# A change to a kernel

A Trainium2 kernel in raw Bass. Each change is traced through the code before it is run; then its result is given, and at the end why.

## The inputs

From the reference program:

~~~python
D_MODEL = 1024
BATCH = 1
SEQ = 1024
DEPTH = 1
DEC_BATCH = 1
DEC_SEQ = 64
PAST_LEN = 512
CHUNK = 64
Q_BLOCK = 128
D_LRU = 1024
N_LRU_HEADS = 8
LRU_HEAD = D_LRU // N_LRU_HEADS
CONV_W = 4
LRU_C = 8.0
N_HEADS = 8
N_KV_HEADS = 2
HEAD_DIM = 128
GROUP = N_HEADS // N_KV_HEADS
D_ATT = N_HEADS * HEAD_DIM
KV_DIM = N_KV_HEADS * HEAD_DIM
N_IDX_HEADS = 8
IDX_DIM = 64
TOPK_MAX = 256
D_MIX = D_LRU + D_ATT
IN_SPLITS = (D_LRU, D_LRU, D_ATT, KV_DIM, KV_DIM, D_ATT, N_IDX_HEADS * IDX_DIM, IDX_DIM, N_IDX_HEADS)
IN_OFFSETS = (1024, 2048, 3072, 3328, 3584, 4608, 5120, 5184)
D_IN = 5192
EPS = 1e-6
kernel_name = "hybrid_rglru_dsa_stream_step"
_drawn_inputs = setup_inputs
def setup_inputs(seed: int = 0) -> dict:
    key = jax.random.key(seed)
    ks = jax.random.split(key, 24)
    f32 = jnp.float32
    nrm = lambda k, s, sc: jax.random.normal(k, s, f32) * sc
    u = jax.random.uniform(ks[20], (DEPTH, D_LRU), f32, 0.9, 0.999)
    p = u ** (1.0 / LRU_C)
    lru_lambda = jnp.log(p) - jnp.log1p(-p)
    return {
        "x_prompt": nrm(ks[0], (BATCH, SEQ, D_MODEL), 1.0),
        "x_sample": nrm(ks[1], (DEC_BATCH, DEC_SEQ, D_MODEL), 1.0),
        "c_prompt": nrm(ks[2], (BATCH, D_MODEL), 1.0),
        "c_sample": nrm(ks[3], (DEC_BATCH, D_MODEL), 1.0),
        "cache_k": nrm(ks[4], (DEPTH, DEC_BATCH, PAST_LEN, N_KV_HEADS, HEAD_DIM), 1.0),
        "cache_v": nrm(ks[5], (DEPTH, DEC_BATCH, PAST_LEN, N_KV_HEADS, HEAD_DIM), 1.0),
        "cache_idx_k": nrm(ks[6], (DEPTH, DEC_BATCH, PAST_LEN, IDX_DIM), 1.0),
        "state_lru_h": nrm(ks[7], (DEPTH, DEC_BATCH, D_LRU), 0.5),
        "state_conv": nrm(ks[8], (DEPTH, DEC_BATCH, CONV_W - 1, D_LRU), 1.0),
        "w_mod": nrm(ks[9], (DEPTH, D_MODEL, 3 * D_MODEL), 0.5 * D_MODEL ** -0.5),
        "b_mod": nrm(ks[10], (DEPTH, 3 * D_MODEL), 0.02),
        "g_norm": 1.0 + nrm(ks[11], (DEPTH, D_MODEL), 0.02),
        "w_in": nrm(ks[12], (DEPTH, D_MODEL, D_IN), D_MODEL ** -0.5),
        "conv_w": nrm(ks[13], (DEPTH, CONV_W, D_LRU), CONV_W ** -0.5),
        "conv_b": nrm(ks[14], (DEPTH, D_LRU), 0.02),
        "w_r": nrm(ks[15], (DEPTH, N_LRU_HEADS, LRU_HEAD, LRU_HEAD), LRU_HEAD ** -0.5),
        "b_r": nrm(ks[16], (DEPTH, N_LRU_HEADS, LRU_HEAD), 0.02),
        "w_i": nrm(ks[17], (DEPTH, N_LRU_HEADS, LRU_HEAD, LRU_HEAD), LRU_HEAD ** -0.5),
        "b_i": nrm(ks[18], (DEPTH, N_LRU_HEADS, LRU_HEAD), 0.02),
        "lru_lambda": lru_lambda,
        "g_a": 1.0 + nrm(ks[19], (DEPTH, D_LRU), 0.02),
        "g_b": 1.0 + nrm(ks[21], (DEPTH, D_ATT), 0.02),
        "w_out": nrm(ks[22], (DEPTH, D_MIX, D_MODEL), D_MIX ** -0.5),
        "g_final": 1.0 + nrm(ks[23], (D_MODEL,), 0.02),
    }
def setup_inputs(seed=0):
    import zlib
    import numpy as np
    out = dict(_drawn_inputs(seed))
    spreads = {}
    factors = {'g_norm': 2.771, 'b_r': 8.0, 'b_i': 7.042, 'g_a': 8.0, 'g_b': 8.0, 'g_final': 2.902}
    for name, (base, spread) in spreads.items():
        noise = np.random.default_rng([zlib.crc32(name.encode()), seed]).standard_normal(out[name].shape)
        drawn = base * np.exp(spread * noise) if base else spread * noise
        out[name] = __import__('jax').numpy.asarray(drawn.astype(out[name].dtype))
    for name, factor in factors.items():
        out[name] = (out[name] * factor).astype(out[name].dtype)
    return out
~~~

## The kernel

This version passes the check below. Parts that the changes do not touch are left out, as marked.

~~~python
import concourse.bass as bass
import concourse.mybir as mybir
import numpy as np
from concourse.alu_op_type import AluOpType as ALU
F32 = mybir.dt.float32
F32R = mybir.dt.float32r
BF16 = mybir.dt.bfloat16
ACT = mybir.ActivationFunctionType
AX = mybir.AxisListType
P = 128
D = 1024
KT = D // P
# ... lines 13 to 15 left out
TP = S0 + T_SAMPLE
NCH = 3
CH = TP // NCH
CHUNK = 64
PAST = 512
NKEY = T_PROMPT + PAST + T_SAMPLE
NH, NKV, GROUP = 8, 2, 4
# ... lines 23 to 25 left out
NEG = -3.4028234663852886e38
TAKEN = -3.0e38
BIAS = -1.0e30
SM_SCALE = P ** -0.5
IW_SCALE = (NH * IDX) ** -0.5
NT = 9
ROUND_ONE_TILES = (7, 6, 5, 4, 3, 2)
# ... lines 33 to 35 left out
J_IQ, J_Q, J_K, J_V, J_LRU, J_ZB, J_END = 1, 5, 13, 15, 17, 33, 41
S_LRU, S_ZB = 17, 49
SETS_PER_STEP = 4
def tile_at(i):
    return (i * P, P) if i < NT - 1 else (S0, T_SAMPLE)
def keys_of(i):
    return (0, P * (i + 1)) if i < NT - 1 else (T_PROMPT, PAST + T_SAMPLE)
def pieces_of(i):
    n = keys_of(i)[1]
    if n <= 512:
        return [(0, n)]
    return [(0, n // 2), (n // 2, n - n // 2)]
def score_at(i):
    if i == NT - 1:
        return sum(P * (t + 1) for t in range(2, 8))
    return sum(P * (t + 1) for t in range(2, i))
def bias_at(i):
    return sum(P * (t + 1) for t in range(min(i, NT - 1)))
# ... lines 54 to 60 stand in the diff
    k0, n = keys_of(i)
    return [(k0 + P * t, min(P, n - P * t)) for t in range((n + P - 1) // P)]
OUT_ORDER = [(0, 0), (1, 0), (2, 0), (3, 0), (0, 1), (1, 1)]
# ... lines 64 to 69 stand in the diff
def attention_order():
    steps = [("head", u) for u in range(GROUP)] + [("turn", 0)]
# ... lines 72 to 74 left out
        for _ in range(min(n, INSIDE * KT - fills)):
# ... lines 76 to 80 left out
    for a, (i, g) in enumerate(PASSES):
        kts = len(key_tiles(i))
        more = a + 1 < len(PASSES)
        heads = [("head", u) for u in range(GROUP * (a + 1), GROUP * (a + 2))] if more else []
        at_once = -(-GROUP // max(1, kts - 3))
        for t in range(kts):
# ... lines 87 to 100 left out
            heads = heads[at_once:]
# ... lines 102 to 108 left out
MOD_CH = 2 * D // MOD_CHUNKS
EARLY_TILES = (0, 1, 2, 3)
# ... lines 111 to 120 stand in the diff
        return nc.alloc_semaphore(name)
    base = (nc.sbuf_base + 31) // 32 * 32
    def at(name, shape, dt, off):
# ... lines 124 to 132 left out
        def take(self, name, shape, dt):
            t = at(name, shape, dt, self.end)
            self.end += nbytes(shape, dt)
            assert self.end <= nc.sbuf_usable_end, (name, self.end)
            return t
    keep = Zone(base)
# ... lines 139 to 148 left out
    soft = keep.take("soft", [P, 4, KT], F32)
    ssq = keep.take("ssq", [P, 3, NT], F32)
    norm_v = keep.take("norm_v", [P, NT], F32)
    norm_q = keep.take("norm_q", [P, NT], F32)
    norm_t = keep.take("norm_t", [P, NT], F32)
    rstd = keep.take("rstd", [P, 3, NT], F32)
    iw = keep.take("iw", [P, NT, NH], F32)
    best = keep.take("best", [P, 7, 8], F32)
    held = soft[:, 0, 0:1]
    lasts = keep.take("lasts", [P, 8, 8], F32)
    lasts_t = keep.take("lasts_t", [64, P], F32)
    hsq = keep.take("hsq", [P, TP], F32)
    zone_scores = keep.end
    scores = keep.take("scores", [P, SCORES], F32)
    zone_h = keep.end
    zh = Zone(zone_h)
    h_hi = zh.take("h_hi", [P, KT, TP], F32R)
    h_lo = zh.take("h_lo", [P, KT, TP], F32R)
# ... lines 167 to 174 left out
    w_hi = zw.take("w_hi", [P, 2, KT, P], F32R)
    w_lo = zw.take("w_lo", [P, 2, KT, P], F32R)
    zone_s = zw.end
    zs = Zone(zone_s)
    stage = zs.take("stage", [P, 2, TP], F32)
# ... lines 180 to 187 left out
    ik_lo = z.take("ik_lo", [P, NKEY], F32R)
# ... lines 189 to 194 stand in the diff
    conv_hi = z.take("conv_hi", [P, TP], F32R)
# ... lines 196 to 200 left out
    mult = z.take("mult", [P, TP], F32)
# ... lines 202 to 210 left out
    k_hi = zx.take("k_hi", [P, NKV, NKEY], F32R)
    k_lo = zx.take("k_lo", [P, NKV, NKEY], F32R)
# ... lines 213 to 216 left out
    k_raw = z.take("k_raw", [P, NKV, NKEY], F32)
# ... lines 218 to 221 left out
    q_raw = z.take("q_raw", [P, NH, P], F32)
    pt_lo = z.take("pt_lo", [P, 2, 512], F32R)
    q_hi = z.take("q_hi", [P, NH, P], F32R)
    q_lo = z.take("q_lo", [P, NH, P], F32R)
    diag_b = z.take("diag_b", [P, 4, P], F32)
    zone_bias = z.end
    bias = z.take("bias", [P, BIASES], BF16)
# ... lines 229 to 233 left out
    probs_a = z.take("probs_a", [P, 4, D], F32)
    diag_a = z.take("diag_a", [P, 4, P], F32)
    probs_c = at("probs_c", [P, 8, 2 * P], F32, zone_scores)
    probs_b = at("probs_b", [P, 4, D], F32, zone_wsplit)
    z = Zone(zone_h)
    woa_hi = z.take("woa_hi", [P, KT, D], F32R)
    woa_lo = z.take("woa_lo", [P, KT, D], F32R)
    zone_pt = z.end
    pt_hi = z.take("pt_hi", [P, 2, 512], F32R)
    small = z.take("small", [P, 4, 8], F32)
    wo_raw = at("wo_raw", [P, 2, D], F32, zone_w)
    z = Zone(zone_x)
    wob_hi = z.take("wob_hi", [P, KT, D], F32R)
    wob_lo = z.take("wob_lo", [P, KT, D], F32R)
# ... lines 248 to 258 left out
    ps = nc.alloc_psum_tensor("ps", [P, 8, 512], F32)
# ... lines 260 to 266 left out
    def f32(ap):
        return ap.bitcast(F32)
# ... lines 269 to 279 left out
    w_lo_done = sem("w_lo_done")
    set_ready = sem("set_ready")
    set_read = sem("set_read")
# ... lines 283 to 309 left out
    iq_done = sem("iq_done")
    iw_done = sem("iw_done")
    ik_out = sem("ik_out")
# ... lines 313 to 318 stand in the diff
    kv_t = sem("kv_t")
# ... lines 320 to 349 left out
    ck_t = sem("ck_t")
# ... lines 351 to 356 stand in the diff
    bias_done = sem("bias_done")
    q_in = [sem(f"q_in{i}") for i in range(2)]
    q_hi_done = sem("q_hi_done")
    q_lo_done = sem("q_lo_done")
    zb_in = [sem(f"zb_in{i}") for i in range(2)]
    qk_ready = sem("qk_ready")
    logits = sem("logits")
    max_neg = sem("max_neg")
    exp_done = sem("exp_done")
# ... lines 366 to 378 left out
    wo_in = [sem(f"wo_in{i}") for i in range(2)]
    wo_hi_done = sem("wo_hi_done")
# ... lines 381 to 397 left out
    def split3(k, w_part_hi, w_part_lo, x_hi, x_lo, out, first, last):
        nc.tensor.matmul(out, w_part_hi, x_hi, start=first, stop=False)
        nc.tensor.matmul(out, w_part_hi, x_lo, start=False, stop=False)
        return nc.tensor.matmul(out, w_part_lo, x_hi, start=False, stop=last)
    block = nc.Block()
    with block:
        @block.sync
        def _(sp):
# ... lines 406 to 477 left out
                    sp.dma_start(kv_dst[m - 1][1], kv_rows[0:T_SAMPLE, (m - 1) % 2, 8, :]).then_inc(kv_out[(m - 1) % 2], 16)
# ... lines 479 to 485 stand in the diff
            sp.dma_start(kv_dst[3][0], kv_rows[:, 1, 0:8, :]).then_inc(kv_out[1], 16)
# ... lines 487 to 548 left out
            def load_wo(k):
                if k < 2:
                    sp.wait_ge(w_lo_done, J_END)
                elif k < KT + 2:
                    sp.wait_ge(wo_lo_done, k - 1)
                else:
                    sp.wait_ge(wob_lo_done, k - KT - 1)
                sp.dma_start(wo_raw[:, k % 2, :], w_out[k]).then_inc(wo_in[k % 2], 16)
            def load_q(p_):
                i, g = PASSES[p_]
# ... lines 559 to 564 stand in the diff
                    sp.wait_ge(q_lo_done, p_ - 1)
                heads = slice(GROUP * g, GROUP * (g + 1))
                sp.dma_start(q_raw[:, heads, 0:rows_],
                             q_s[heads, :, t0:t0 + rows_].rearrange("h p t -> p h t")).then_inc(q_in[g], 16)
            def load_zb(p_):
# ... lines 570 to 576 left out
                heads = slice(GROUP * g, GROUP * (g + 1))
# ... lines 578 to 593 left out
            for p_, (i, g) in enumerate(PASSES):
# ... lines 595 to 602 stand in the diff
                if p_ + 2 < len(PASSES):
# ... lines 604 to 649 left out
        def _(pool):
# ... lines 651 to 657 left out
            def split_w(j, slot, width=P):
                pool.wait_ge(w_hi_done, j + 1)
                pool.tensor_tensor(w_lo[:, slot, :, 0:width], w_raw[:, slot, :, 0:width],
                                   f32(w_hi[:, slot, :, 0:width]), ALU.subtract).then_inc(w_lo_done, 1)
            split_w(0, 0, 72)
            split_w(1, 1)
            for k in POOL_LOW:
                pool.wait_ge(h_hi_done, k + 1)
# ... lines 666 to 672 stand in the diff
                split_w(j, j % 2)
            def split_gates(i):
                pool.wait_ge(gw_hi_done, i + 1)
                pool.tensor_tensor(gw_lo[:, :, :], gw_raw[:, :, :], f32(gw_hi[:, :, :]), ALU.subtract).then_inc(gw_lo_done, 1)
# ... lines 677 to 699 left out
            def scale_zb(m):
                slot = (J_ZB + m) % 2
# ... lines 702 to 707 stand in the diff
            square_hidden(7)
            for m in range(1, KT):
# ... lines 710 to 712 left out
                if m == 3:
                    pool.wait_ge(v_hi_done, 2)
                    pool.tensor_tensor(v_lo[:, 0:12, :], v_raw[:, 0:12, :], f32(v_hi[:, 0:12, :]),
                                       ALU.subtract).then_inc(v_lo_done, 1)
                    pool.tensor_tensor(v_lo[0:T_SAMPLE, 12, :], v_raw[0:T_SAMPLE, 12, :],
# ... lines 718 to 737 stand in the diff
                if kind == "head":
# ... lines 739 to 747 stand in the diff
                elif kind == "out":
                    t0, r = tile_at(PASSES[n][0])
                    pool.wait_ge(o_sq_done, n + 1)
                    pool.tensor_tensor(o_sq[:, 0:2 * r], o_sq[:, 0:2 * r], o_sq[:, 2 * r:4 * r], ALU.add).then_inc(osum, 1)
# ... lines 752 to 758 left out
        def _(act):
# ... lines 760 to 769 left out
            def root(n, rows_=P, cols=slice(0, NT)):
                act.wait_ge(rs_step, 6 * n + 1)
                nc.scalar.activation(norm_q[0:rows_, cols], norm_v[0:rows_, cols], ACT.Sqrt).then_inc(rs_sqrt, 1)
# ... lines 773 to 793 left out
            def split_w(slot, loads, s_before=None, width=P):
                act.wait_ge(w_landed[slot], loads * 16)
                if s_before is not None:
                    act.wait_ge(set_ready, s_before)
                nc.scalar.activation(w_hi[:, slot, :, 0:width], w_raw[:, slot, :, 0:width], ACT.Copy).then_inc(w_hi_done, 1)
# ... lines 799 to 803 left out
            def read_set(s, dst, func, m=P, bias=None):
                for c in range(NCH):
                    act.wait_ge(set_ready, s * 3 + (c + 1))
                    b = 3 * (read_set.parity) + c
                    d = dst[0:m, CH * c:CH * (c + 1)]
                    if bias is None:
                        x = nc.scalar.activation(d, ps[0:m, b, 0:CH], func)
                    else:
                        x = nc.scalar.activation(d, ps[0:m, b, 0:CH], func, bias=bias)
                    x.then_inc(set_read, 1)
                read_set.parity = 1 - read_set.parity
# ... lines 815 to 823 left out
            for m in range(4):
# ... lines 825 to 827 left out
                if m >= 2:
                    act.wait_ge(iq_done, 4 * (m - 1))
                read_set(j, stage[:, j % 2, :], ACT.Copy)
                split_w(j % 2, (j + 2) // 2 + 1, 3 * j + 3)
            for u, (i, h, p_) in enumerate(INDEX_UNITS):
# ... lines 833 to 858 stand in the diff
                nc.scalar.activation(kv_rows[:, slot, 0:4, :], ps[:, 6, :].rearrange("p (t w) -> p t w", w=P),
                                     ACT.Copy).then_inc(kv_read, 1)
# ... lines 861 to 936 left out
            def read_zb(m, s):
                slot = (J_ZB + m) % 2
                act.wait_ge(staged[slot], 16 * (m // 2) + 80)
                read_set(s, stage[:, slot, :], ACT.Silu)
# ... lines 941 to 948 stand in the diff
                if m == 3:
                    act.wait_ge(v_in, 48)
                    nc.scalar.activation(v_hi[:, 0:12, :], v_raw[:, 0:12, :], ACT.Copy).then_inc(v_hi_done, 1)
                    nc.scalar.activation(v_hi[0:T_SAMPLE, 12, :], v_raw[0:T_SAMPLE, 12, :], ACT.Copy).then_inc(v_hi_done, 1)
                if m == 5:
# ... lines 954 to 957 left out
                    nc.scalar.activation(lasts_t[:, :], ps[0:64, 7, 0:P], ACT.Copy).then_inc(lasts_read, 1)
                    act.wait_ge(k_in, 64)
                    for g in range(NKV):
                        act.wait_ge(ck_t, g + 1)
# ... lines 962 to 979 stand in the diff
                if e >= 2:
                    act.wait_ge(proj_ready, e - 1)
# ... lines 982 to 1005 stand in the diff
                elif kind == "turn":
# ... lines 1007 to 1057 left out
        def _(pe):
# ... lines 1059 to 1098 left out
            def project(j, s, slot, width=P, first=False):
                pe.wait_ge(w_lo_done, j + 1)
                for c in range(NCH):
                    if not first:
                        pe.wait_ge(set_read, s * 3 + (c + 1 - 6))
                    out = ps[0:width, 3 * project.parity + c, 0:CH]
                    for k in range(KT):
                        cols = slice(CH * c, CH * (c + 1))
                        x = split3(k, w_hi[:, slot, k, 0:width], w_lo[:, slot, k, 0:width],
                                   h_hi[:, k, cols], h_lo[:, k, cols], out, k == 0, k == KT - 1)
                    x.then_inc(set_ready, 1)
                project.parity = 1 - project.parity
# ... lines 1111 to 1147 left out
            for u, (i, h, p_) in enumerate(INDEX_UNITS):
                t0, rows_ = tile_at(i)
                off, n = pieces_of(i)[p_]
                k0 = keys_of(i)[0] + off
                if u >= 2:
                    pe.wait_ge(relu_done, u - 1)
                out = ps[0:rows_, 6 + u % 2, 0:n]
# ... lines 1155 to 1161 stand in the diff
                slot = (J_K + m) % 2
                pe.wait_ge(set_read, 3 * (J_K + m) + 3)
# ... lines 1164 to 1220 left out
            for g in range(NKV):
                pe.wait_ge(ssa_read if g == 0 else lasts_read, 2 if g == 0 else 1)
                for t in range(4):
# ... lines 1224 to 1231 stand in the diff
                wh, wl = (woa_hi, woa_lo) if half == 0 else (wob_hi, wob_lo)
                b = 2 if e < INSIDE else 2 * ((e - INSIDE) % 4)
                for q in range(2):
                    cols = slice(512 * q, 512 * (q + 1))
# ... lines 1236 to 1238 left out
            def probs_of(u):
                if u >= GROUP * SMALL_PASS:
                    return probs_c[:, u % 8, :]
# ... lines 1242 to 1266 stand in the diff
                    rows_, kr = tile_at(i)[1], key_tiles(i)[t][1]
# ... lines 1268 to 1276 left out
                elif kind == "mix":
                    p_, t = TURNS[n]
                    i, g = PASSES[p_]
                    rows_ = tile_at(i)[1]
# ... lines 1281 to 1286 stand in the diff
                    kt, cols = key // P, slice(P * g, P * (g + 1))
                    split3(0, v_hi[0:kr, kt, cols], v_lo[0:kr, kt, cols], pt_hi[0:kr, n % 2, 0:GROUP * rows_],
# ... lines 1289 to 1340 left out
        def _(dve):
# ... lines 1342 to 1435 left out
            for m in range(4):
                j = J_IQ + m
                src = stage[:, j % 2, :]
                dve.wait_ge(set_read, 3 * j + 3)
                V.tensor_copy(iq_parts[lower, 2 * m, :], src[lower]).then_inc(iq_done, 1)
                V.tensor_copy(iq_parts[upper, 2 * m + 1, :], src[upper]).then_inc(iq_done, 1)
                dve.wait_ge(iq_done, 4 * m + 2)
                V.tensor_tensor(iq_parts[upper, 2 * m, :], src[lower], f32(iq_parts[lower, 2 * m, :]),
# ... lines 1444 to 1466 stand in the diff
                         best[0:tile_at(i)[1], min(i, 8) - 2, :]) for i in tiles}
                dve.wait_ge(select, before)
                V.memset(held, 0.0)
                for i in tiles:
                    V.max(w[i][1], w[i][0]).then_inc(select, 1)
                dve.wait_ge(select, before + len(tiles))
# ... lines 1473 to 1484 stand in the diff
            def col(v, i):
# ... lines 1486 to 1494 left out
            def lru_step(i, last):
# ... lines 1496 to 1516 left out
                done = 2 * len(EARLY)
                for tiles in LATE:
# ... lines 1519 to 1524 stand in the diff
            n_select += PER_STEP * KT
# ... lines 1526 to 1540 stand in the diff
            dve.wait_ge(kv_out[1], 64)
            dve.wait_ge(ya_out, 129)
            dve.wait_ge(select, n_select)
# ... lines 1544 to 1546 left out
            for i in (0, 1):
                end = bias_at(i) + P * (i + 1)
# ... lines 1549 to 1554 left out
            def probs_of(u):
                if u >= GROUP * SMALL_PASS:
                    return probs_c[:, u % 8, :]
                return probs_a[:, u % 8, :] if u % 8 < 4 else probs_b[:, u % 8 - 4, :]
# ... lines 1559 to 1578 left out
            for kind, n in attention_order():
                if kind == "head":
                    p_ = n // GROUP
                    i, g = PASSES[p_]
                    rows_, keys = tile_at(i)[1], keys_of(i)[1]
                    dve.wait_ge(qk_ready, n + 1)
# ... lines 1585 to 1591 stand in the diff
                    dve.wait_ge(logits, n + 1)
                    V.tensor_scalar(small[0:rows_, 1, c:c + 1], small[0:rows_, 0, c:c + 1], -SM_SCALE, None,
                                    ALU.mult).then_inc(max_neg, 1)
# ... lines 1595 to 1643 left out
            for t in range(NT):
# ... lines 1645 to 1657 left out
                V.tensor_tensor(y, w, x_res[r, t % 2, :], ALU.add).then_inc(out_step, 1)
                dve.wait_ge(fin_sq, t + 1)
                inv_rms(4 + t, ssq[:, 0, :], rstd[:, 0, :], rows_, slice(t, t + 1))
                V.scalar_tensor_tensor(y, y, rstd[r, 0, t:t + 1], gf_rows[r, :], ALU.mult, ALU.mult).then_inc(fin_done, 1)
# ... lines 1662 to 1667 stand in the diff
        "state_conv", "w_mod", "b_mod", "g_norm", "w_in", "conv_w", "conv_b", "w_r", "b_r", "w_i", "b_i",
# ... lines 1669 to 1688 left out
~~~

## The check

Each version is built for the chip and then run in the instruction-level simulator with its race detector on. The run must end, and the outputs must be finite and agree with the reference within bounds. A version can fail by a data race, a semaphore race, a deadlock, NaN or inf, wrong values, a read of memory that it has not written, or a refusal by the build. The simulator fills memory that was never written with NaN and refuses most reads of bytes that still belong to an earlier tile.

## Change 1, to the kernel above

~~~diff
--- before.py
+++ after.py
@@ -54,7 +54,22 @@
 SCORES = score_at(NT - 1) + PAST + T_SAMPLE
 BIASES = bias_at(NT - 1) + PAST + T_SAMPLE
 INDEX_TILES = (7, 6, 5, 4, 3, 2, 8)
-INDEX_UNITS = [(i, h, p) for i in INDEX_TILES for h in range(NH) for p in range(len(pieces_of(i)))]
+POOL_TILES = (3, 8)
+def index_units():
+    parts = [[(i, h, p) for i in INDEX_TILES if (i in POOL_TILES) == pool for h in range(NH)
+              for p in range(len(pieces_of(i)))] for pool in (False, True)]
+    spread = [((n + 0.5) / len(part), unit) for part in parts for n, unit in enumerate(part)]
+    return [unit for _, unit in sorted(spread)]
+INDEX_UNITS = index_units()
+def units_before(u):
+    pool = INDEX_UNITS[u][0] in POOL_TILES
+    return sum((i in POOL_TILES) == pool for i, _, _ in INDEX_UNITS[:u])
+POOL_UNITS = sum(i in POOL_TILES for i, _, _ in INDEX_UNITS)
+DVE_UNITS = len(INDEX_UNITS) - POOL_UNITS
+Q_INSIDE = 2
+Q_STEPS = [(b, c, k) for b in range(Q_INSIDE) for c in range(NCH) for k in range(KT)]
+def q_step_after(u):
+    return Q_STEPS[u // 2] if u % 2 and u // 2 < len(Q_STEPS) else None
 PASSES = [(i, g) for i in (2, 8, 3, 4, 5, 6, 7, 1, 0) for g in range(NKV)]
 SMALL_PASS = PASSES.index((1, 0))
 def key_tiles(i):
@@ -64,6 +79,7 @@
 for _t in range(4, NT):
     OUT_ORDER += [(_t, 0), (_t - 2, 1)]
 OUT_ORDER += [(NT - 2, 1), (NT - 1, 1)]
+WO_PASS = 4
 INSIDE = 2
 FILL_AFTER = {SMALL_PASS: 1, SMALL_PASS + 1: 2, SMALL_PASS + 2: 2, SMALL_PASS + 3: 4}
 FILL_BEFORE = {SMALL_PASS + 1: 1, SMALL_PASS + 2: 3}
@@ -111,10 +127,14 @@
 LATE_TILES = (4, 5, 6, 7, 8)
 POOL_LOW = (2, 5)
 SHARED_ROUNDS = TOPK_S // 8
-Q_ROUNDS = 14
+Q_ROUNDS = 12
 TOPK_ROUNDS = TOPK_P // 8
+FIRST_TILES = (7, 6)
+FIRST_ROUNDS = (7, 7, 7, 6, 6, 6)
+FIRST_SELECTION = 1 + max(units_before(u) for u, (i, _, _) in enumerate(INDEX_UNITS) if i in FIRST_TILES)
+BEFORE_LRU = (ROUND_ONE_TILES, (5, 4, 3, 2))
 EARLY = (5, 4, 3, 2)
-LATE = ((7, 6), (7, 6))
+LATE = ((7, 6), (7, 6, 3, 2))
 PER_STEP = 2 * (len(EARLY) + sum(len(tiles) for tiles in LATE))
 def build(nc, a):
     def sem(name):
@@ -189,6 +209,7 @@
     relu = z.take("relu", [P, 3, 512], F32)
     ikw_rows = z.take("ikw_rows", [P, NT, 72], F32)
     cache_ik = z.take("cache_ik", [P, 4, IDX], F32)
+    relu_pool = z.take("relu_pool", [P, 2, 512], F32)
     z = Zone(zone_x)
     padded = z.take("padded", [P, TP + 4], F32)
     conv = z.take("conv", [P, TP], F32)
@@ -313,6 +334,7 @@
     index_ready = sem("index_ready")
     relu_done = sem("relu_done")
     index_added = sem("index_added")
+    pool_added = sem("pool_added")
     masked = sem("masked")
     select = sem("select")
     staged = [sem(f"staged_out{i}") for i in range(2)]
@@ -351,6 +373,7 @@
     ck_read = sem("ck_read")
     k_hi_done = sem("k_hi_done")
     k_lo_done = sem("k_lo_done")
+    k_lo_dve = sem("k_lo_dve")
     v_in = sem("v_in")
     v_hi_done = sem("v_hi_done")
     v_lo_done = sem("v_lo_done")
@@ -479,7 +502,8 @@
             def load_gates(i):
                 sp.dma_start(gw_raw[:, 0, :], a["w_r"][0, bass.ds(i, 1)].rearrange("h i j -> (h i) j")).then_inc(gw_in, 16)
                 sp.dma_start(gw_raw[:, 1, :], a["w_i"][0, bass.ds(i, 1)].rearrange("h i j -> (h i) j")).then_inc(gw_in, 16)
-            sp.wait_ge(index_added, len(INDEX_UNITS))
+            sp.wait_ge(index_added, DVE_UNITS)
+            sp.wait_ge(pool_added, 2 * POOL_UNITS)
             sp.wait_ge(ik_out, 32)
             load_gates(0)
             sp.wait_ge(kv_read, 12)
@@ -559,6 +583,7 @@
                 t0, rows_ = tile_at(i)
                 if p_ == 0:
                     sp.wait_ge(k_lo_done, 1)
+                    sp.wait_ge(k_lo_dve, 1)
                     for s in range(2):
                         sp.wait_ge(staged[s], 16 * 4)
                 if p_ >= 2:
@@ -595,8 +620,8 @@
                 t0, rows_ = tile_at(i)
                 if p_ + 2 < len(PASSES):
                     load_q(p_ + 2)
-                if p_ + 2 < KT + 2:
-                    load_wo(p_ + 2)
+                if 0 <= p_ - WO_PASS < KT:
+                    load_wo(p_ - WO_PASS + 2)
                 sp.wait_ge(yb_done, p_ + 1)
                 sp.dma_start(y_s[1, GROUP * g:GROUP * (g + 1), :, t0:t0 + rows_].rearrange("h p t -> p h t"),
                              y_b[:, 0:GROUP * rows_].rearrange("p (h t) -> p h t", h=GROUP)).then_inc(yb_out, 16)
@@ -666,7 +691,27 @@
                 pool.tensor_tensor(h_lo[:, k, :], x_t[:, k, :], f32(h_hi[:, k, :]), ALU.subtract).then_inc(h_lo_pool, 1)
             for j in range(2, J_Q + 2):
                 split_w(j, j % 2)
-            with pool.Fori(0, 4) as i:
+            pool.wait_ge(iw_done, 2)
+            for u, (i, h, p_) in enumerate(INDEX_UNITS):
+                if u == len(Q_STEPS) + 4:
+                    split_w(J_Q + 2, J_Q % 2)
+                if i not in POOL_TILES:
+                    continue
+                rows_ = tile_at(i)[1]
+                off, n = pieces_of(i)[p_]
+                v = units_before(u)
+                out = scores[0:rows_, score_at(i) + off:score_at(i) + off + n]
+                r = relu_pool[0:rows_, v % 2, 0:n]
+                weights = iw[0:rows_, i, h:h + 1].broadcast_to([rows_, n])
+                pool.wait_ge(relu_done, u + 1)
+                if h == 0:
+                    pool.tensor_tensor(out, r, weights, ALU.mult).then_inc(pool_added, 2)
+                else:
+                    pool.tensor_tensor(r, r, weights, ALU.mult).then_inc(pool_added, 1)
+                    pool.wait_ge(pool_added, 2 * v + 1)
+                    pool.tensor_tensor(out, out, r, ALU.add).then_inc(pool_added, 1)
+            split_w(J_Q + 3, (J_Q + 1) % 2)
+            with pool.Fori(1, 4) as i:
                 for u in range(2):
                     split_w(i * 2 + (J_Q + 2 + u), (J_Q + u) % 2)
             for j in range(J_K + 2, J_LRU + 2):
@@ -702,6 +747,13 @@
                 pool.wait_ge(set_read, 3 * (S_ZB + m) + 3 if m else 3 * (S_ZB - 2) + 3)
                 pool.tensor_tensor(stage[:, slot, :], stage[:, slot, :],
                                    vec[:, V_GB + m:V_GB + m + 1].broadcast_to([P, TP]), ALU.mult).then_inc(zb_scaled, 1)
+            def split_q(p_):
+                i, g = PASSES[p_]
+                rows_ = tile_at(i)[1]
+                heads = slice(GROUP * g, GROUP * (g + 1))
+                pool.wait_ge(q_hi_done, p_ + 1)
+                pool.tensor_tensor(q_lo[:, heads, 0:rows_], q_raw[:, heads, 0:rows_], f32(q_hi[:, heads, 0:rows_]),
+                                   ALU.subtract).then_inc(q_lo_done, 1)
             gate_conv(7)
             scale_zb(0)
             split_w(J_ZB + 3, (J_ZB + 3) % 2)
@@ -718,20 +770,14 @@
                                        f32(v_hi[0:T_SAMPLE, 12, :]), ALU.subtract).then_inc(v_lo_done, 1)
                 if m == 5:
                     pool.wait_ge(k_hi_done, 1)
-                    pool.tensor_tensor(k_lo[:, :, :], k_raw[:, :, :], f32(k_hi[:, :, :]), ALU.subtract).then_inc(k_lo_done, 1)
-            def split_q(p_):
-                i, g = PASSES[p_]
-                rows_ = tile_at(i)[1]
-                heads = slice(GROUP * g, GROUP * (g + 1))
-                pool.wait_ge(q_hi_done, p_ + 1)
-                pool.tensor_tensor(q_lo[:, heads, 0:rows_], q_raw[:, heads, 0:rows_], f32(q_hi[:, heads, 0:rows_]),
-                                   ALU.subtract).then_inc(q_lo_done, 1)
+                    pool.tensor_tensor(k_lo[:, 0, :], k_raw[:, 0, :], f32(k_hi[:, 0, :]), ALU.subtract).then_inc(k_lo_done, 1)
+                if m == 6:
+                    split_q(0)
             def split_y(e):
                 rows_ = tile_at(OUT_ORDER[e][0])[1]
                 pool.wait_ge(y_hi_done, e + 1)
                 pool.tensor_tensor(y_lo[:, e % 2, :, 0:rows_], y_raw[:, e % 2, :, 0:rows_],
                                    f32(y_hi[:, e % 2, :, 0:rows_]), ALU.subtract).then_inc(y_lo_done, 1)
-            split_q(0)
             pool.wait_ge(ssa_ready, 1)
             pool.memset(hsq[:, :], 0.0).then_inc(osum, 1)
             for kind, n in attention_order():
@@ -739,9 +785,10 @@
                     p_ = n // GROUP
                     if n % GROUP == GROUP - 1 and p_ + 1 < len(PASSES):
                         split_q(p_ + 1)
-                    if n % GROUP == GROUP - 1 and p_ < KT:
-                        pool.wait_ge(wo_hi_done, p_ + 1)
-                        pool.tensor_tensor(woa_lo[:, p_, :], wo_raw[:, p_ % 2, :], f32(woa_hi[:, p_, :]),
+                    k = p_ - WO_PASS
+                    if n % GROUP == GROUP - 1 and 0 <= k < KT:
+                        pool.wait_ge(wo_hi_done, k + 1)
+                        pool.tensor_tensor(woa_lo[:, k, :], wo_raw[:, k % 2, :], f32(woa_hi[:, k, :]),
                                            ALU.subtract).then_inc(wo_lo_done, 1)
                 elif kind == "prep":
                     split_y(n)
@@ -833,26 +880,38 @@
                 rows_ = tile_at(i)[1]
                 n = pieces_of(i)[p_][1]
                 act.wait_ge(index_ready, u + 1)
-                if u >= 3:
-                    act.wait_ge(index_added, u - 2)
-                nc.scalar.activation(relu[0:rows_, u % 3, 0:n], ps[0:rows_, 6 + u % 2, 0:n], ACT.Relu).then_inc(relu_done, 1)
-            act.wait_ge(iq_done, 16)
-            def read_q(i, u):
-                slot = (J_Q + u) % 2
-                if not isinstance(i, int):
-                    act.wait_ge(staged[slot], i * 16)
-                read_set(i * 2 + (J_Q + u), stage[:, slot, :], ACT.Copy)
-                split_w(slot, i + ((J_Q + 2 + u) // 2 + 1), i * 6 + (3 * (J_Q + u) + 3))
-            for u in range(2):
-                read_q(0, u)
+                v = units_before(u)
+                if i in POOL_TILES:
+                    dst = relu_pool[0:rows_, v % 2, 0:n]
+                    if v >= 2:
+                        act.wait_ge(pool_added, 2 * (v - 1))
+                else:
+                    dst = relu[0:rows_, v % 3, 0:n]
+                    if v >= 3:
+                        act.wait_ge(index_added, v - 2)
+                nc.scalar.activation(dst, ps[0:rows_, 6 + u % 2, 0:n], ACT.Relu).then_inc(relu_done, 1)
+                b, c, k = q_step_after(u) or (0, 0, 0)
+                if k == KT - 1:
+                    j = J_Q + b
+                    act.wait_ge(set_ready, 3 * j + c + 1)
+                    act.wait_ge(iq_done, 16)
+                    nc.scalar.activation(stage[:, j % 2, CH * c:CH * (c + 1)], ps[:, 3 * (j % 2) + c, 0:CH],
+                                         ACT.Copy).then_inc(set_read, 1)
+                    if c == NCH - 1:
+                        split_w(j % 2, (j + 2) // 2 + 1, 3 * j + 3)
+            read_set.parity = J_Q % 2
             with act.Fori(1, 4) as i:
                 for u in range(2):
-                    read_q(i, u)
+                    slot = (J_Q + u) % 2
+                    act.wait_ge(staged[slot], i * 16)
+                    read_set(i * 2 + (J_Q + u), stage[:, slot, :], ACT.Copy)
+                    split_w(slot, i + ((J_Q + 2 + u) // 2 + 1), i * 6 + (3 * (J_Q + u) + 3))
             def read_rows(m):
                 slot = m % 2
                 if m == 0:
                     act.wait_ge(ik_out, 32)
-                    act.wait_ge(index_added, len(INDEX_UNITS))
+                    act.wait_ge(index_added, DVE_UNITS)
+                    act.wait_ge(pool_added, 2 * POOL_UNITS)
                 if m >= 2:
                     act.wait_ge(kv_out[slot], 32)
                 act.wait_ge(kv_t, 3 * m + 1)
@@ -941,8 +1000,34 @@
             with act.Fori(0, 7) as i:
                 lru_step(i, False)
             lru_step(7, True)
+            def split_q(p_):
+                i, g = PASSES[p_]
+                rows_ = tile_at(i)[1]
+                heads = slice(GROUP * g, GROUP * (g + 1))
+                act.wait_ge(q_in[g], 16 * (p_ // 2 + 1))
+                if p_ >= 2:
+                    act.wait_ge(qk_ready, GROUP * (p_ - 1))
+                nc.scalar.activation(q_hi[:, heads, 0:rows_], q_raw[:, heads, 0:rows_], ACT.Copy).then_inc(q_hi_done, 1)
+            def probs_of(u):
+                if u >= GROUP * SMALL_PASS:
+                    return probs_c[:, u % 8, :]
+                return probs_a[:, u % 8, :] if u % 8 < 4 else probs_b[:, u % 8 - 4, :]
+            def exponentials(n):
+                i, g = PASSES[n // GROUP]
+                rows_, keys = tile_at(i)[1], keys_of(i)[1]
+                w = probs_of(n)[0:rows_, 0:keys]
+                act.wait_ge(max_neg, n + 1)
+                nc.scalar.activation(w, w, ACT.Exp, bias=small[0:rows_, 1, n % 8:n % 8 + 1], scale=SM_SCALE,
+                                     accum_out=small[0:rows_, 2, n % 8:n % 8 + 1]).then_inc(exp_done, 1)
+                p_ = n // GROUP
+                if n % GROUP == GROUP - 1 and p_ + 1 < len(PASSES):
+                    split_q(p_ + 1)
+                k = p_ - WO_PASS
+                if n % GROUP == GROUP - 1 and 0 <= k < KT:
+                    act.wait_ge(wo_in[k % 2], 16 * (k // 2 + 1))
+                    nc.scalar.activation(woa_hi[:, k, :], wo_raw[:, k % 2, :], ACT.Copy).then_inc(wo_hi_done, 1)
             read_set.parity = (S_ZB + 1) % 2
-            for m in range(1, KT):
+            for m in range(1, KT - 1):
                 if J_ZB + 2 + m < J_END:
                     split_w((J_ZB + m) % 2, (J_ZB + 2 + m) // 2 + 1, 3 * (S_ZB + m) + 3)
                 read_zb(m, S_ZB + m)
@@ -962,18 +1047,18 @@
                         nc.scalar.activation(k_raw[:, g, T_PROMPT:T_PROMPT + PAST], ps[:, 6 + g, :], ACT.Copy).then_inc(ck_read, 1)
                     act.wait_ge(ck_read, 2)
                     nc.scalar.activation(k_hi[:, :, :], k_raw[:, :, :], ACT.Copy).then_inc(k_hi_done, 1)
-            def split_q(p_):
-                i, g = PASSES[p_]
-                rows_ = tile_at(i)[1]
-                heads = slice(GROUP * g, GROUP * (g + 1))
-                act.wait_ge(q_in[g], 16 * (p_ // 2 + 1))
-                if p_ >= 2:
-                    act.wait_ge(qk_ready, GROUP * (p_ - 1))
-                nc.scalar.activation(q_hi[:, heads, 0:rows_], q_raw[:, heads, 0:rows_], ACT.Copy).then_inc(q_hi_done, 1)
-            def probs_of(u):
-                if u >= GROUP * SMALL_PASS:
-                    return probs_c[:, u % 8, :]
-                return probs_a[:, u % 8, :] if u % 8 < 4 else probs_b[:, u % 8 - 4, :]
+                if m == 6:
+                    split_q(0)
+                    root(2)
+            slot = (J_ZB + 7) % 2
+            act.wait_ge(staged[slot], 16 * 3 + 80)
+            for c in range(NCH):
+                if c == NCH - 1:
+                    for n in range(GROUP):
+                        exponentials(n)
+                act.wait_ge(set_ready, 3 * (S_ZB + 7) + c + 1)
+                nc.scalar.activation(stage[:, slot, CH * c:CH * (c + 1)], ps[:, 3 * ((S_ZB + 7) % 2) + c, 0:CH],
+                                     ACT.Silu).then_inc(set_read, 1)
             def split_y(e):
                 rows_ = tile_at(OUT_ORDER[e][0])[1]
                 act.wait_ge(y_in[e % 2], 16 * (e // 2 + 1))
@@ -982,24 +1067,9 @@
                 else:
                     act.wait_ge(turned, TURNS_UPTO[SMALL_PASS - 1])
                 nc.scalar.activation(y_hi[:, e % 2, :, 0:rows_], y_raw[:, e % 2, :, 0:rows_], ACT.Copy).then_inc(y_hi_done, 1)
-            split_q(0)
-            root(2)
-            def exponentials(n):
-                i, g = PASSES[n // GROUP]
-                rows_, keys = tile_at(i)[1], keys_of(i)[1]
-                w = probs_of(n)[0:rows_, 0:keys]
-                act.wait_ge(max_neg, n + 1)
-                nc.scalar.activation(w, w, ACT.Exp, bias=small[0:rows_, 1, n % 8:n % 8 + 1], scale=SM_SCALE,
-                                     accum_out=small[0:rows_, 2, n % 8:n % 8 + 1]).then_inc(exp_done, 1)
-                p_ = n // GROUP
-                if n % GROUP == GROUP - 1 and p_ + 1 < len(PASSES):
-                    split_q(p_ + 1)
-                if n % GROUP == GROUP - 1 and p_ < KT:
-                    act.wait_ge(wo_in[p_ % 2], 16 * (p_ // 2 + 1))
-                    nc.scalar.activation(woa_hi[:, p_, :], wo_raw[:, p_ % 2, :], ACT.Copy).then_inc(wo_hi_done, 1)
             due = []
             for kind, n in attention_order():
-                if kind == "head":
+                if kind == "head" and n >= GROUP:
                     for u in due:
                         exponentials(u)
                     due = [n]
@@ -1155,7 +1225,18 @@
                 nc.tensor.matmul(out, iq_parts[:, h, t0:t0 + rows_], ik_hi[:, k0:k0 + n], start=True, stop=False)
                 nc.tensor.matmul(out, iq_parts[:, h, t0:t0 + rows_], ik_lo[:, k0:k0 + n], start=False,
                                  stop=True).then_inc(index_ready, 1)
-            with pe.Fori(0, 4) as i:
+                if q_step_after(u):
+                    b, c, k = q_step_after(u)
+                    j, cols = J_Q + b, slice(CH * c, CH * (c + 1))
+                    if k == 0:
+                        pe.wait_ge(w_lo_done, j + 1)
+                        pe.wait_ge(set_read, 3 * j + c + 1 - 6)
+                    x = split3(k, w_hi[:, j % 2, k, :], w_lo[:, j % 2, k, :], h_hi[:, k, cols], h_lo[:, k, cols],
+                               ps[:, 3 * (j % 2) + c, 0:CH], k == 0, k == KT - 1)
+                    if k == KT - 1:
+                        x.then_inc(set_ready, 1)
+            project.parity = J_Q % 2
+            with pe.Fori(1, 4) as i:
                 for u in range(2):
                     project(i * 2 + (J_Q + u), i * 2 + (J_Q + u), (J_Q + u) % 2)
             def turn_rows(m):
@@ -1224,8 +1305,6 @@
                     x = nc.tensor.transpose(ps[:, 6 + g, P * t:P * (t + 1)], cache_k_rows[:, t, P * g:P * (g + 1)], ident[:, :])
                 x.then_inc(ck_t, 1)
             project(J_ZB + 6, S_ZB + 6, (J_ZB + 6) % 2)
-            project(J_ZB + 7, S_ZB + 7, (J_ZB + 7) % 2)
-            pe.wait_ge(ck_read, 2)
             def out_step_of(e, k):
                 t, half = OUT_ORDER[e]
                 rows_ = tile_at(t)[1]
@@ -1242,25 +1321,43 @@
                 return probs_a[:, u % 8, :] if u % 8 < 4 else probs_b[:, u % 8 - 4, :]
             def diag_of(u):
                 return diag_a[:, u % 8, :] if u % 8 < 4 else diag_b[:, u % 8 - 4, :]
-            pe.wait_ge(k_lo_done, 1)
+            def logits_of(n):
+                p_ = n // GROUP
+                i, g = PASSES[p_]
+                rows_ = tile_at(i)[1]
+                k0, keys = keys_of(i)
+                h = n % 8
+                if n % GROUP == 0:
+                    pe.wait_ge(q_lo_done, p_ + 1)
+                if n >= 2:
+                    pe.wait_ge(logits, n - 1)
+                for q in range((keys + 511) // 512):
+                    off, w = 512 * q, min(512, keys - 512 * q)
+                    cols = slice(k0 + off, k0 + off + w)
+                    x = split3(0, q_hi[:, h, 0:rows_], q_lo[:, h, 0:rows_], k_hi[:, g, cols], k_lo[:, g, cols],
+                               ps[0:rows_, logits_bank(n) + q, 0:w], True, True)
+                x.then_inc(qk_ready, 1)
+            pe.wait_ge(w_lo_done, J_ZB + 8)
+            for c in range(NCH):
+                pe.wait_ge(set_read, 3 * (S_ZB + 7) + c + 1 - 6)
+                cols = slice(CH * c, CH * (c + 1))
+                slot = (J_ZB + 7) % 2
+                for k in range(KT):
+                    x = split3(k, w_hi[:, slot, k, :], w_lo[:, slot, k, :], h_hi[:, k, cols], h_lo[:, k, cols],
+                               ps[:, 3 * ((S_ZB + 7) % 2) + c, 0:CH], k == 0, k == KT - 1)
+                x.then_inc(set_ready, 1)
+                if c == 0:
+                    pe.wait_ge(ck_read, 2)
+                    pe.wait_ge(k_lo_done, 1)
+                    pe.wait_ge(k_lo_dve, 1)
+                if c < 2:
+                    logits_of(2 * c)
+                    logits_of(2 * c + 1)
             pe.wait_ge(set_read, 3 * (S_ZB + 7) + 3)
             for kind, n in attention_order():
                 if kind == "head":
-                    p_ = n // GROUP
-                    i, g = PASSES[p_]
-                    rows_ = tile_at(i)[1]
-                    k0, keys = keys_of(i)
-                    h = n % 8
-                    if n % GROUP == 0:
-                        pe.wait_ge(q_lo_done, p_ + 1)
-                    if n >= 2:
-                        pe.wait_ge(logits, n - 1)
-                    for q in range((keys + 511) // 512):
-                        off, w = 512 * q, min(512, keys - 512 * q)
-                        cols = slice(k0 + off, k0 + off + w)
-                        x = split3(0, q_hi[:, h, 0:rows_], q_lo[:, h, 0:rows_], k_hi[:, g, cols], k_lo[:, g, cols],
-                                   ps[0:rows_, logits_bank(n) + q, 0:w], True, True)
-                    x.then_inc(qk_ready, 1)
+                    if n >= GROUP:
+                        logits_of(n)
                 elif kind == "turn":
                     p_, t = TURNS[n]
                     i = PASSES[p_][0]
@@ -1281,6 +1378,7 @@
                     key, kr = key_tiles(i)[t]
                     if n == 0:
                         pe.wait_ge(v_lo_done, 2)
+                        pe.wait_ge(logits, GROUP)
                     if t == 0 and p_ >= 2:
                         pe.wait_ge(yb_done, p_ - 1)
                     pe.wait_ge(pt_lo_done, n + 1)
@@ -1444,23 +1542,47 @@
                                 ALU.subtract).then_inc(iq_done, 1)
                 V.tensor_tensor(iq_parts[lower, 2 * m + 1, :], src[upper], f32(iq_parts[upper, 2 * m + 1, :]),
                                 ALU.subtract).then_inc(iq_done, 1)
+            def mask(i):
+                end = score_at(i) + P * (i + 1)
+                V.memset(scores[0:CHUNK, end - CHUNK:end], NEG).then_inc(masked, 1)
+            V.memset(soft[:, 3, 0:1], 0.0).then_inc(select, 1)
             dve.wait_ge(iw_done, 2)
             for u, (i, h, p_) in enumerate(INDEX_UNITS):
                 rows_ = tile_at(i)[1]
                 off, n = pieces_of(i)[p_]
                 out = scores[0:rows_, score_at(i) + off:score_at(i) + off + n]
+                if i in POOL_TILES:
+                    continue
+                v = units_before(u)
                 dve.wait_ge(relu_done, u + 1)
                 if h == 0:
-                    x = V.tensor_scalar(out, relu[0:rows_, u % 3, 0:n], iw[0:rows_, i, h:h + 1], None, ALU.mult)
+                    x = V.tensor_scalar(out, relu[0:rows_, v % 3, 0:n], iw[0:rows_, i, h:h + 1], None, ALU.mult)
                 else:
-                    dve.wait_ge(index_added, u - len(pieces_of(i)) + 1)
-                    x = V.scalar_tensor_tensor(out, relu[0:rows_, u % 3, 0:n], iw[0:rows_, i, h:h + 1], out,
+                    dve.wait_ge(index_added, v - len(pieces_of(i)) + 1)
+                    x = V.scalar_tensor_tensor(out, relu[0:rows_, v % 3, 0:n], iw[0:rows_, i, h:h + 1], out,
                                                ALU.mult, ALU.add)
                 x.then_inc(index_added, 1)
-            dve.wait_ge(index_added, len(INDEX_UNITS))
+                v += 1 - FIRST_SELECTION
+                if v == 0:
+                    dve.wait_ge(index_added, FIRST_SELECTION)
+                    for tile in FIRST_TILES:
+                        mask(tile)
+                    dve.wait_ge(masked, len(FIRST_TILES))
+                if v > 0 and v % 3 == 0 and v // 3 <= 2 * len(FIRST_ROUNDS):
+                    step = v // 3 - 1
+                    tile = FIRST_ROUNDS[step // 2]
+                    w = scores[:, score_at(tile):score_at(tile) + keys_of(tile)[1]]
+                    b = best[:, tile - 2, :]
+                    dve.wait_ge(select, step + 1)
+                    if step % 2 == 0:
+                        V.max(b, w).then_inc(select, 1)
+                    else:
+                        V.match_replace(w, b, w, TAKEN).then_inc(select, 1)
+            dve.wait_ge(index_added, DVE_UNITS)
+            dve.wait_ge(pool_added, 2 * POOL_UNITS)
             for i in ROUND_ONE_TILES:
-                end = score_at(i) + P * (i + 1)
-                V.memset(scores[0:CHUNK, end - CHUNK:end], NEG).then_inc(masked, 1)
+                if i not in FIRST_TILES:
+                    mask(i)
             dve.wait_ge(masked, len(ROUND_ONE_TILES))
             def select_round(tiles, before):
                 w = {i: (scores[0:tile_at(i)[1], score_at(i):score_at(i) + keys_of(i)[1]],
@@ -1473,12 +1595,10 @@
                 V.memset(held, 0.0)
                 for i in tiles:
                     V.match_replace(w[i][0], w[i][1], w[i][0], TAKEN).then_inc(select, 1)
-            V.memset(soft[:, 3, 0:1], 0.0).then_inc(select, 1)
+            n_select = 1 + 2 * len(FIRST_ROUNDS)
             with dve.Fori(0, Q_ROUNDS) as i:
-                select_round(INDEX_TILES, i * 14 + 1)
-            with dve.Fori(0, SHARED_ROUNDS - Q_ROUNDS) as i:
-                select_round((8,), i * 2 + (14 * Q_ROUNDS + 1))
-            n_select = 1 + 14 * Q_ROUNDS + 2 * (SHARED_ROUNDS - Q_ROUNDS)
+                select_round(INDEX_TILES, i * 14 + n_select)
+            n_select += 14 * Q_ROUNDS
             V.memset(padded[:, 0:3], 0.0).then_inc(taps, 1)
             V.memset(soft[:, 1, 0:1], 0.0).then_inc(lru, 1)
             V.memset(soft[:, 2, 0:1], 0.0).then_inc(ya_out, 1)
@@ -1519,6 +1639,9 @@
                     select_round(tiles, i * PER_STEP + (n_select + done))
                     done += 2 * len(tiles)
             other_taps(0)
+            for tiles in BEFORE_LRU:
+                select_round(tiles, n_select)
+                n_select += 2 * len(tiles)
             with dve.Fori(0, 7) as i:
                 lru_step(i, False)
             lru_step(7, True)
@@ -1526,15 +1649,21 @@
             dve.wait_ge(gate_ready, KT)
             V.tensor_tensor(gate_cols[:, :, :], ps[:, 7, 0:16].rearrange("p (m b) -> p m b", b=2),
                             vec[:, V_GATE:V_GATE + 8].unsqueeze(2).broadcast_to([P, 8, 2]), ALU.add).then_inc(gate_read, 1)
-            left = {i: TOPK_ROUNDS - Q_ROUNDS - KT * sum(i in tiles for tiles in (EARLY, *LATE)) for i in ROUND_ONE_TILES}
-            few = min(left.values())
-            with dve.Fori(0, few) as i:
-                select_round(ROUND_ONE_TILES, i * 12 + n_select)
-            n_select += 12 * few
-            others = tuple(i for i in ROUND_ONE_TILES if left[i] > few)
-            with dve.Fori(0, max(left.values()) - few) as i:
-                select_round(others, i * (2 * len(others)) + n_select)
-            n_select += 2 * len(others) * (max(left.values()) - few)
+            with dve.Fori(0, SHARED_ROUNDS - Q_ROUNDS) as i:
+                select_round((8,), i * 2 + n_select)
+            n_select += 2 * (SHARED_ROUNDS - Q_ROUNDS)
+            left = {i: TOPK_ROUNDS - Q_ROUNDS - FIRST_ROUNDS.count(i) - sum(i in tiles for tiles in BEFORE_LRU)
+                    - KT * sum(i in tiles for tiles in (EARLY, *LATE)) for i in ROUND_ONE_TILES}
+            while any(left.values()):
+                tiles = tuple(i for i in ROUND_ONE_TILES if left[i])
+                rounds = min(left[i] for i in tiles)
+                with dve.Fori(0, rounds) as i:
+                    select_round(tiles, i * (2 * len(tiles)) + n_select)
+                n_select += 2 * len(tiles) * rounds
+                for i in tiles:
+                    left[i] -= rounds
+            dve.wait_ge(k_hi_done, 1)
+            V.tensor_tensor(k_lo[:, 1, :], k_raw[:, 1, :], f32(k_hi[:, 1, :]), ALU.subtract).then_inc(k_lo_dve, 1)
             dve.wait_ge(ssa_read, 2)
             inv_rms(2, ssq[:, 1, :], rstd[:, 1, :])
             dve.wait_ge(kv_out[0], 64)
@@ -1585,7 +1714,7 @@
                     if n >= 8:
                         dve.wait_ge(turned, TURNS_UPTO[p_ - 2])
                     b = logits_bank(n)
-                    src = ps[0:rows_, b:b + 2, :].rearrange("p b n -> p (b n)")[:, 0:keys]
+                    src = ps[0:rows_, b:b + (keys + 511) // 512, :].rearrange("p b n -> p (b n)")[:, 0:keys]
                     c = n % 8
                     V.tensor_tensor_reduce(probs_of(n)[0:rows_, 0:keys], src, bias[0:rows_, bias_at(i):bias_at(i) + keys],
                                            1.0, NEG, ALU.add, ALU.max, small[0:rows_, 0, c:c + 1]).then_inc(logits, 1)
@@ -1662,6 +1791,8 @@
                 if t + 3 < NT:
                     scale_first(t + 3)
 def logits_bank(u):
+    if u < GROUP:
+        return 6 + u % 2
     return u % 2 if u >= GROUP * SMALL_PASS else 2 * (u % 2)
 TURNS_UPTO = [sum(len(key_tiles(i)) for i, _ in PASSES[:p + 1]) for p in range(len(PASSES))]
 _INS = ["x_prompt", "x_sample", "c_prompt", "c_sample", "cache_k", "cache_v", "cache_idx_k", "state_lru_h",
~~~

### Trace

1. Hunks, in order.
- Constants: `POOL_TILES`, `index_units`, `units_before`, `Q_STEPS`, `WO_PASS = 4`, `Q_ROUNDS` 14 to 12, `FIRST_ROUNDS`, `BEFORE_LRU`, `LATE`.
- SBUF and semaphores: `relu_pool` (4 KiB per partition), `pool_added`, `k_lo_dve`.
- SP: gate loads wait for both index counts; `load_q(0)` also waits on `k_lo_dve`; `load_wo` shifts by four passes.
- Pool: index units of tiles 3 and 8; two weight splits moved; half of `k_lo`; `split_q(0)` at m == 6.
- ACT: relu routed to two buffers; q sets 5 and 6 read in the index loop; last zb set unrolled by chunk, with `exponentials(0..3)` before chunk 2.
- PE: q steps between index units; heads 0 to 3 between the chunks of the last zb set, in banks 6 and 7.
- DVE: early selection rounds, new round schedule, half of `k_lo`, `src` bank width.

2. Index units. DVE tiles 7, 6, 5, 4 give 64 units and tile 2 gives 8, so 72. Pool tile 3 gives 8 and tile 8 gives 16, so 24. The total is 96, and odd u from 1 to 95 gives 48 q steps, equal to `len(Q_STEPS)`. Every step is issued.

3. Does `pool_added` count correctly? Before unit v it is 2v. With h == 0 one instruction adds 2; otherwise the product adds 1, `pool.wait_ge(pool_added, 2 * v + 1)` holds, and the sum adds 1. The wait also covers earlier sums into `out`. ACT refills slot v%2 at 2(v-1), meaning units through v-2 are done. Final value 48 = `2 * POOL_UNITS`. Operands are all SBUF, legal for Pool.

4. DVE side: relu slot v%3 is refilled at `index_added` v-2, so units through v-3 are done. For `FIRST_SELECTION`, tiles 7 and 6 hold DVE units 0 to 31, giving 32. Steps fire at shifted v = 3, 6, ..., 36, original v up to 67, below 72. Step 0 waits select 1 (the memset), step 11 waits 12; `n_select` is 13 = 1 + 12.

5. Rounds left, from 32: tile 7 gives 32-12-3-1-16 = 0, and tile 6 the same. Tiles 5 and 4 give 32-12-2-8 = 10. Tiles 3 and 2 give 32-12-2-16 = 2. `while any` runs 2 rounds of four tiles and 8 rounds of two. Nothing goes negative. `PER_STEP` = 2*(4+2+4) = 20 matches `done`.

6. Q steps: j = 5 uses banks 3 to 5, j = 6 banks 0 to 2; index matmuls use 6 and 7. PE waits `set_read` 3j+c+1-6, the read of the set two before. At u = 47 ACT waits set_ready 18 and splits w 7; Pool asks for w_hi_done 8 at u = 52, later in its stream. At u = 95 ACT splits w 8, which Pool's `split_w(J_Q + 3, ...)` follows. The loops resume at j = 7 with parity 1.

7. Last zb set: S_ZB+7 = 56, banks 0 to 2. PE issues chunk 0, heads 0 and 1, chunk 1, heads 2 and 3, chunk 2. Banks 6 and 7 were released by `ck_read` 2. Keys of tile 2 are 384, one bank, and DVE's `src` takes one bank. Banks are sound here.

8. Could ACT's `exponentials` before chunk 2 lock up? They need `max_neg`, hence `qk_ready`, which PE gives before chunk 2. `load_q(0)` needs `k_lo_dve`, which DVE issues before `inv_rms(2)`. Where SP calls `load_q(0)` relative to the staging of the zb sets is left out, so that edge stays open.

9. Which bytes do heads 0 to 3 write while PE still reads `h_hi` and `h_lo` for chunks 1 and 2? `small` is in the second zone at `zone_h`: `woa_hi` 8*1024*4 = 32768, `woa_lo` to 65536, `pt_hi` 2*512*4 to 69632, then `small` 69632 to 69760. `h_hi` and `h_lo` begin at the same `zone_h` and take 2*8*TP*4 = 64*TP bytes. TP = S0 + 64 with S0 at least 1024 for eight tiles of 128, so TP is at least 1088. Chunks cover 3*(TP//3) columns; 1088 would leave two sample columns uncovered, so a covering TP is at least 1089 and `h_lo` ends at 69696 or beyond. The exact S0 is left out, but any covering value overlaps `small`.

10. With TP = 1089, `h_lo[:, 7, :]` starts at 60*1089 = 65340; byte 69632 is column (69632-65340)/4 = 1073. Columns 1073 to 1088 then share bytes with `small[:, 0:2, :]`. With 1092 the start is 65520 and `small` covers columns 1028 to 1059. Either range lies in chunk 2 (726 or 728 upward), among sample tokens.

11. Is the reuse ordered? DVE waits `qk_ready` n+1, then writes `small[0:rows_, 0, c:c + 1]` through `tensor_tensor_reduce`, then slot 1 under `max_neg`. PE's chunk 2 reads `h_lo[:, k, cols]` at k = 7 after `logits_of(3)`. Head 3's increment releases DVE while chunk 2's matmuls follow; DVE waits for no `set_ready` of chunk 2 in the printed lines, and chunk 2 waits only `set_read` 3*56+3-6 = 165. Read and write are unordered. Head 0's write is even ordered before chunk 2, through `logits` 1 in `logits_of(2)`, so the low part is already destroyed there. Formerly all heads followed `pe.wait_ge(set_read, 3 * (S_ZB + 7) + 3)`, after every read of `h_lo`.

12. Other reuse: `woa_hi` at `zone_h` is written from pass 4 on, after `h` is finished. `probs_b` over the split weights starts with head 4, whose logits follow the set_read wait. `probs_a` serves heads 0 to 3 and is outside `zone_h`. Only `small` is exposed.

13. Ranking: the overlap of `small` with the tail of `h_lo` is certain for any covering TP, and DVE's writes for head 3 are unordered with PE's chunk 2 reads, so the race detector should report it. Wrong sample values would follow from the same overlap, and the hidden SP order could give a deadlock. The forecast is a data race.

Verdict before the run: it fails with a data race (chance of passing: 9 in 100).

### Result

The version failed with a data race.

~~~text
RaceCondition: Single-core race (core 0)
READ(h_lo_72) without proper synchronization with prior op WRITE(small_130) which is DVE instruction #834, but this READ is only synchronized with DVE instructions through #833.
Prior Instruction I-7846 : DVE TensorScalarPtr wait:S[logits]>=2 out=[dt.float32@small_130_set+9:[[32, 128], [1, 1]]] in=[dt.float32@small_130_set+1:[[32, 128], [1, 1]], -0.08838834764831845] op0=AluOpType.mult reverse0=False op1=AluOpType.bypass reverse1=False apply_transpose=False is_tensor_scalar_addr=False is_scalar_tensor_tensor=False is_tensor_tensor_scan=False negate_second_output=False  update:S[max_neg]++1
Current Instruction I-4875 :  PE Matmult out=[dt.float32@ps_set+1024:[[4096, 128], [1, 364]]] in=[dt.float32r@h_lo_72_set+8372:[[8736, 128], [1, 364]], dt.float32r@w_hi_77_set+896:[[2048, 128], [1, 128]]] start_tensor_calc=False stop_tensor_calc=False tile_size=(128, 128) tile_position=(0, 0) 
~~~

## Trying a fix

Steps 9 to 11 hold. The row 8736 gives TP = 1092, and `h_lo_72` at +8372 is k = 7, chunk 2. DVE #834 writes `small_130`+9 after `logits` 2. `best` is free after `dve.wait_ge(select, n_select)` and lies outside `zone_h`, so it can hold these values.

~~~diff
--- before.py
+++ after.py
@@ -262,5 +262,5 @@
     zone_pt = z.end
     pt_hi = z.take("pt_hi", [P, 2, 512], F32R)
-    small = z.take("small", [P, 4, 8], F32)
+    small = best
     wo_raw = at("wo_raw", [P, 2, D], F32, zone_w)
     z = Zone(zone_x)
~~~

`best` has seven rows of eight floats, enough for the four rows of `small`, and costs no space. DVE's wait on `select` closes every selection round before head 0, so the reuse is ordered, and `h_lo` stays whole. A left-out line may use `best` later. The other risk is a fault the race hid: `split_q(1)` before chunk 2 needs `load_q(1)`, whose place in the SP stream is left out. Chance of passing: 77 in 100.

The patched version passed the check.

The run confirms that holding the values in `best` cures the race, and that `split_q(1)` before chunk 2 does not deadlock in the simulator; the patched version was not run on a chip. It gives up neither an overlap nor a part of the change, adds no wait and takes no space. The reuse rests on `dve.wait_ge(select, n_select)`; no left-out later use of `best` showed in the check. No printed line repeats the slip.

## Why change 1 failed

The deciding rule is the code's own: overlapping addresses used by two engines need an ordering wait between the last read and the next write. Before the change, every chunk of the last zb set preceded every head in PE's stream, and DVE's wait on `qk_ready` n+1 gave that order. The Trainium skill's architecture page calls unsynchronised access by independent engines a real hazard. A chip would be harmed: head 0's first write to `small` is ordered before chunk 2, so low parts of sample tokens are overwritten on every schedule.

The trace in hindsight. The forecast of a data race was right. Steps 9 to 11 decided it and hold. With TP = 1092, the second case of step 10, "columns 1028 to 1059", is exact. Step 11 picks head 3; the message stops at head 1's multiply, and by the same `logits` 2 wait the writes of heads 2 and 3 are unordered too.

Step 8 left the position of `load_q(0)` open; the patched version keeps those printed waits and ended, so the simulator found no deadlock there. Step 5 took 32 rounds from a constant whose line is left out, and step 12 put `probs_a` outside `zone_h` on left-out lines.

To carry over. When a change issues later work before the wait that used to follow the last read of a buffer, add up the byte ranges of everything that work writes, small per-head statistics included, against the buffer still being read.
